# A change to a kernel

A Trainium2 kernel in Tile. Each change is traced through the code before it is run; then its result is given, and at the end why.

## The inputs

From the reference program:

~~~python
D_MODEL = 2048
BATCH = 1
SEQ = 256
DEPTH = 2
CHUNK = 64
N_META = 16
D_FF = 4 * D_MODEL
MIX_WIDTH = D_MODEL
POOL_WIDTH = MIX_WIDTH // 2
POOL_WINDOWS = (2, 4, 8, 16)
POOL_GROUP = POOL_WIDTH // len(POOL_WINDOWS)
SSM_WIDTH = MIX_WIDTH - POOL_WIDTH
SSM_GROUP_CH = 16
SSM_GROUPS = SSM_WIDTH // SSM_GROUP_CH
SSM_STATE = 64
DT_MIN = 0.001
DT_MAX = 0.1
HEAD_DIM = 128
N_HEADS = D_MODEL // HEAD_DIM
N_KV_HEADS = 4
KV_GROUP = N_HEADS // N_KV_HEADS
IDX_HEADS = 16
IDX_DIM = 64
ROPE_THETA = 500000.0
ROPE_FRAC = 4
TOPK_MAX = 256
Q_BLOCK = 128
EPS = 1e-6
N_EVEN = (DEPTH + 1) // 2
N_ODD = DEPTH // 2
Q_W = N_HEADS * HEAD_DIM
KV_W = N_KV_HEADS * HEAD_DIM
IQ_W = IDX_HEADS * IDX_DIM
C_IN_WIDTH = Q_W + 2 * KV_W + IQ_W + IDX_DIM + IDX_HEADS
kernel_name = 'hybrid_pool_s5_dsa_block'
_drawn_inputs = setup_inputs
def setup_inputs(seed: int = 0) -> dict:
    key = jax.random.key(seed)
    ks = jax.random.split(key, 24)
    f32 = jnp.float32
    def nrm(k, shape, s):
        return jax.random.normal(k, shape, f32) * s
    n_idx = jnp.arange(SSM_STATE, dtype=f32)
    return {
        'x': nrm(ks[0], (BATCH, SEQ, D_MODEL), 1.0),
        'meta': nrm(ks[1], (N_META, D_MODEL), 1.0),
        'norm_g': 1.0 + nrm(ks[2], (DEPTH, 4, D_MODEL), 0.02),
        'ab_w_in': nrm(ks[3], (N_EVEN, D_MODEL, MIX_WIDTH), D_MODEL ** -0.5),
        'pool_w': nrm(ks[4], (N_EVEN, len(POOL_WINDOWS), POOL_GROUP, POOL_GROUP), POOL_GROUP ** -0.5),
        'pool_scale': 1.0 + nrm(ks[5], (N_EVEN, POOL_WIDTH), 0.02),
        's5_lambda_re': -0.5 + nrm(ks[6], (N_EVEN, SSM_GROUPS, SSM_STATE), 0.01),
        's5_lambda_im': math.pi * n_idx + nrm(ks[7], (N_EVEN, SSM_GROUPS, SSM_STATE), 0.01),
        's5_log_dt': jax.random.uniform(ks[8], (N_EVEN, SSM_GROUPS), f32, math.log(DT_MIN), math.log(DT_MAX)),
        's5_b_re': nrm(ks[9], (N_EVEN, SSM_GROUPS, SSM_STATE, SSM_GROUP_CH), (2.0 * SSM_GROUP_CH) ** -0.5),
        's5_b_im': nrm(ks[10], (N_EVEN, SSM_GROUPS, SSM_STATE, SSM_GROUP_CH), (2.0 * SSM_GROUP_CH) ** -0.5),
        's5_c_re': nrm(ks[11], (N_EVEN, SSM_GROUPS, SSM_GROUP_CH, SSM_STATE), (2.0 * SSM_STATE) ** -0.5),
        's5_c_im': nrm(ks[12], (N_EVEN, SSM_GROUPS, SSM_GROUP_CH, SSM_STATE), (2.0 * SSM_STATE) ** -0.5),
        's5_d': nrm(ks[13], (N_EVEN, SSM_GROUPS, SSM_GROUP_CH), 1.0),
        's5_w_glu': nrm(ks[14], (N_EVEN, SSM_WIDTH, SSM_WIDTH), SSM_WIDTH ** -0.5),
        'ab_w_out': nrm(ks[15], (N_EVEN, MIX_WIDTH, D_MODEL), MIX_WIDTH ** -0.5),
        'c_w_in': nrm(ks[16], (N_ODD, D_MODEL, C_IN_WIDTH), D_MODEL ** -0.5),
        'c_w_out': nrm(ks[17], (N_ODD, Q_W, D_MODEL), Q_W ** -0.5),
        'mlp_w1': nrm(ks[18], (DEPTH, D_MODEL, D_FF), D_MODEL ** -0.5),
        'mlp_w2': nrm(ks[19], (DEPTH, D_FF, D_MODEL), D_FF ** -0.5),
    }
def setup_inputs(seed=0):
    import zlib
    import numpy as np
    out = dict(_drawn_inputs(seed))
    spreads = {}
    factors = {}
    for name, (base, spread) in spreads.items():
        noise = np.random.default_rng([zlib.crc32(name.encode()), seed]).standard_normal(out[name].shape)
        drawn = base * np.exp(spread * noise) if base else spread * noise
        out[name] = __import__('jax').numpy.asarray(drawn.astype(out[name].dtype))
    for name, factor in factors.items():
        out[name] = (out[name] * factor).astype(out[name].dtype)
    return out
~~~

## The kernel

This version passes the check below. Parts that the changes do not touch are left out, as marked.

~~~python
import math
from contextlib import ExitStack
import numpy as np
import concourse.bass as bass
import concourse.tile as tile
from concourse import mybir
F32 = mybir.dt.float32
F32R = mybir.dt.float32r
I32 = mybir.dt.int32
AF = mybir.ActivationFunctionType
ALU = mybir.AluOpType
AX = mybir.AxisListType.X
MULT, ADD, SUB, MAX = ALU.mult, ALU.add, ALU.subtract, ALU.max
T = 272
D = 2048
META = 16
CHUNK = 64
EPS = 1e-6
NCH = 16
WINDOWS = (2, 4, 8, 16)
L = 8
NK = T // L
NUNIT = 8
TOPK = 64
NH = 16
HD = 128
NEG = -3.0e38
MASKED = 1.0e30
MAGIC = 12582912.0
N_HALF = 684
def f32split(x, bits):
# ... lines 32 to 39 stand in the diff
        self.marks = []
    def mark(self, label):
        self.marks.append((label, self.last.ins.name))
    def next(self, what, size=1024):
        nc, i = self.nc, len(self.plan)
        self.plan.append(what)
        if i % 2 == 0:
            self.tile = self.raw.tile([128, 2048], F32, name="wraw")
            if i >= 8:
                nc.sync.dma_start(out=self.tile, in_=self.wall[i // 2])
        half = slice((i % 2) * 1024, (i % 2) * 1024 + 1024)
# ... lines 51 to 58 stand in the diff
def build(ctx, nc, tc, A, out, dbg=None, stop=None):
    vec, act, pe, sp, pool = nc.vector, nc.scalar, nc.tensor, nc.sync, nc.gpsimd
    sq = nc.gpsimd
    dbg = dbg or (lambda name, ap: None)
    keep = ctx.enter_context(tc.tile_pool(name="keep", bufs=1))
# ... lines 64 to 76 stand in the diff
    def load_h(q):
        sp.dma_start(out=h[q // 2][:, (q % 2) * 4:(q % 2) * 4 + 4, :], in_=A["hT"][:, 4 * q:4 * q + 4, :])
    load_h(0)
# ... lines 80 to 93 stand in the diff
        vec.scalar_tensor_tensor(out=out, in0=in0, scalar=scalar, in1=in1, op0=op0, op1=op1)
    def tsc(out, in0, s1, s2, op0, op1=None):
        if op1 is None:
            vec.tensor_scalar(out=out, in0=in0, scalar1=s1, scalar2=None, op0=op0)
        else:
            vec.tensor_scalar(out=out, in0=in0, scalar1=s1, scalar2=s2, op0=op0, op1=op1)
    def copy(out, in_, scale=1.0):
        act.activation(out=out, in_=in_, func=AF.Copy, scale=scale)
    def split(hi, lo, src):
        copy(hi, src)
        tt(lo, src, hi.bitcast(F32), SUB)
    def three(o, wh, wl, ah, al, first, last):
# ... lines 106 to 162 stand in the diff
        return hi, lo
    def acts(hl, t0=0, n=None):
        hi, lo = hl
        n = n or T - t0
        return lambda c: (hi[c // 8][:, c % 8, t0:t0 + n], lo[c // 8][:, c % 8, t0:t0 + n])
    def normed_split(layer, i, c, hl, t0=0):
        hi, lo = hl[0][c // 8][:, c % 8, t0:], hl[1][c // 8][:, c % 8, t0:]
# ... lines 170 to 178 stand in the diff
            tt(hx(c, t0), hx(c, t0), t[:, :n], ADD)
# ... lines 180 to 226 stand in the diff
        kd = dram.tile([NUNIT, 128, 15 * 16], F32, name="kd")
        qd = dram.tile([NUNIT, 128, 1024], F32, name="qd")
        lam = mx.tile([128, 3, 32], F32, name="lam")
        U = mx.tile([128, 64, NK], F32, name="U")
        S = mx.tile([128, NK, 64], F32, name="S")
        un = resid.tile([128, 8, T], F32, name="acc")
# ... lines 233 to 239 stand in the diff
            if q == 0:
                sp.dma_start(out=ident, in_=A["ident"])
                sp.dma_start(out=lam, in_=A["lam"])
                box["ps"] = ps1()
            for c in range(4 * q, 4 * q + 4):
                normed_split(0, 0, c, a)
            for c in range(4 * q, 4 * q + 4):
                x = tmp.tile([128, T], F32, name="sq", tag="t1", bufs=4)
                act.activation(out=x, in_=hx(c), func=AF.Square)
                for i in range(4):
                    pe.matmul(out=box["ps"][:w, i:i + 1], lhsT=x[:, i * w:i * w + w], rhs=ones[:, 0:1],
                              start=c == 0 and i == 0, stop=c == NCH - 1, skip_group_check=True)
            if q == 3:
# ... lines 253 to 278 stand in the diff
        up = resid.tile([128, 8, T], F32, name="acc")
# ... lines 280 to 286 stand in the diff
        psc = mx.tile([128, 8], F32, name="psc")
        sq.dma_start(out=psc, in_=A["pscale"])
        yp = [apool.tile([128, 8, T], F32R, name="a") for _ in range(2)]
        wp = None
        for g, win in enumerate(WINDOWS):
            u = up[:, 2 * g:2 * g + 2, :]
            cur, sh = u, 1
            while sh < win:
                nxt = tmp.tile([128, 2, T], F32, name="win", tag="t2", bufs=4)
                copy(nxt[:, :, :sh], cur[:, :, :sh])
# ... lines 297 to 307 left out
            pt = pt2()
# ... lines 309 to 313 left out
            for m in range(2):
                c = 2 * g + m
                copy(yp[0][:, c, :], pt[:, m, :T], scale=psc[:, c:c + 1])
                stt(yp[1][:, c, :], pt[:, m, :T], psc[:, c:c + 1], yp[0][:, c, :].bitcast(F32), MULT, SUB)
        dbg("yp_hi", yp[0].bitcast(F32))
        st.mark("pool_w")
        g2 = resid.tile([128, 8, T], F32, name="h")
        gl = [apool.tile([128, 8, T], F32R, name="a") for _ in range(2)]
        outs = y_out(mx, pw, st_tile, U, S, YI, qd, gl, g2)
        for _ in tabs:
            pass
        mix = [resid.tile([128, 8, T], F32, name="acc") for _ in range(2)]
        yget = lambda c: (yp[0][:, c, :], yp[1][:, c, :])
# ... lines 327 to 333 stand in the diff
        dbg("g2", g2)
        ys = [apool.tile([128, 8, T], F32R, name="a") for _ in range(2)]
        gget = lambda c: (gl[0][:, c, :], gl[1][:, c, :])
# ... lines 337 to 363 stand in the diff
        def t(dt=F32, w=32):
            if (n[0] % 1024) + w > 1024:
                n[0] += 1024 - n[0] % 1024
            x = space[n[0] // 1024][:, n[0] % 1024:n[0] % 1024 + w]
            n[0] += w
            return x.bitcast(dt) if dt != F32 else x
        def accurate_exp(x):
            k, r, p, ki, e = t(), t(), t(), t(I32), t()
            tsc(k, x, 1.0 / math.log(2.0), MAGIC, MULT, ADD)
            tsc(k, k, MAGIC, None, SUB)
# ... lines 374 to 452 left out
        vec.reciprocal(out=den, in_=den)
# ... lines 454 to 467 left out
        pr, pi = (t(w=288).rearrange("p (a m) -> p a m", m=9) for _ in range(2))
# ... lines 469 to 473 left out
        for m in (1, 2, 4):
# ... lines 475 to 483 left out
            tt(pi[:, :, o], xr, bi, MULT)
            tt(w, xi, br, MULT)
            tt(pi[:, :, o], pi[:, :, o], w, ADD)
        ard = mx.tile([128, 32, 2, 9], F32, name="ard")
        aix = mx.tile([128, 32, 2, 9], F32, name="aix")
        for i in range(2):
            vec.tensor_copy(ard[:, :, i, :], pr)
        vec.tensor_copy(aix[:, :, 0, :], pi)
        tsc(aix[:, :, 1, :], pi, -1.0, None, MULT)
        return f1, f2, ard, aix
# ... lines 494 to 506 stand in the diff
            f2u = f2[:, 4 * i:4 * i + 4, :].rearrange("p a r -> p (a r)")[:, :, None].to_broadcast([128, 8, 16])
            x1 = mx.tile([128, 8, 16], F32, name="x1", bufs=2)
            x2 = mx.tile([128, 8, 16], F32, name="x2", bufs=2)
            tt(x1, b, f1u, MULT)
            tt(x2, bs, f2u, MULT)
            tt(x1, x1, x2, ADD)
            copy(x2.rearrange("p (a r) c -> p a r c", r=2), x1.rearrange("p (a r) c -> p a r c", r=2)[:, :, ::-1, :])
            ad = ard[:, 4 * i:4 * i + 4].rearrange("p a r m -> p (a r) m")
            ax = aix[:, 4 * i:4 * i + 4].rearrange("p a r m -> p (a r) m")
            qf, wf = st_tile("q"), st_tile("w")
            q, w = (x.rearrange("p (a j c) -> p a j c", a=8, j=8) for x in (qf, wf))
# ... lines 518 to 540 stand in the diff
            p4, w4 = (x.rearrange("p (a j c) -> p a j c", a=8, j=8) for x in (p, w))
            tt(p4, ad[:, :, 8:0:-1][:, :, :, None].to_broadcast(sh), x1[:, :, None, :].to_broadcast(sh), MULT)
# ... lines 543 to 552 stand in the diff
                    x = 2 * (g // 2) + ri
                    o = 64 * (g % 2)
                    pe.matmul(out=ps[o:o + 64, NK * x:NK * x + NK], lhsT=m1[:, 128 * x + o:128 * x + o + 64],
                              rhs=U[:, 8 * i + g, :], start=True, stop=True)
            copy(S[:, :, 8 * i:8 * i + 8].rearrange("p k x -> p x k"),
                 ps[:, :8 * NK].rearrange("p (x k) -> p x k", k=NK))
        def toeplitz(p):
            tz = mx.tile([128, 2, 8, 128], F32, name="tz")
            src = kd[2 * p:2 * p + 2].rearrange("u (g c) x -> c (u g) x", c=16)
# ... lines 562 to 565 left out
        def inside(p, tz):
            for u in range(2):
                i = 2 * p + u
                py = ps1()
# ... lines 570 to 585 left out
                yield
        inside(3, tz)
    def y_out(mx, pw, st_tile, U, S, YI, qd, gl, g2):
        a8, x8 = pw[2][:, :, :, 8], pw[3][:, :, :, 8]
        qs = {}
# ... lines 591 to 615 stand in the diff
                pe.transpose(pd[:, NK * j:NK * j + NK], yt[:, j].rearrange("p g c -> p (g c)"), ident[:NK, :NK])
            y = tmp.tile([128, T], F32, name="y", tag="t1", bufs=4)
            copy(y.rearrange("p (k j) -> p j k", j=L), pd[:, :T].rearrange("p (j k) -> p j k", j=L))
            w = tmp.tile([128, T], F32, name="w", tag="t1", bufs=4)
            act.activation(out=w, in_=y, func=AF.Square)
            tsc(w, w, 0.044715, 1.0, MULT, ADD)
            tt(w, w, y, MULT)
            act.activation(out=w, in_=w, func=AF.Tanh, scale=math.sqrt(2.0 / math.pi))
            stt(g2[:, i, :], w, 1.0, y, ADD, MULT)
            copy(gl[0][:, i, :], g2[:, i, :], scale=0.5)
            stt(gl[1][:, i, :], g2[:, i, :], 0.5, gl[0][:, i, :].bitcast(F32), MULT, SUB)
        for k in range(1, NK - 1):
            hp = S[:, k - 1, :].rearrange("p (a r) -> p a r", r=2)
            hk = S[:, k, :].rearrange("p (a r) -> p a r", r=2)
            w1 = mx.tile([128, 32, 2], F32, name="w1", bufs=2)
            w2 = mx.tile([128, 32, 2], F32, name="w2", bufs=2)
# ... lines 632 to 647 left out
            if i % 2:
                yield
        turn(NUNIT - 1)
    def mixer1(a, at):
        aget = acts(a)
# ... lines 653 to 665 stand in the diff
        KI = slot[:, 6 * T:7 * T]
        V = at.tile([128, 3, 512], F32, name="V")
        rk = at.tile([32, 4, T], F32, name="rk", tag="xs", bufs=2)
        sp.dma_start(out=rk, in_=A["rope_k"])
# ... lines 670 to 689 stand in the diff
        for x in range(2):
            hi, lo = st.next(("c_in", 1024 * x, 8, 4096, 80), 640)
            for i in range(8):
                ah, al = aget(8 * x + i)
                three(pt[:80, :T], hi[:, 80 * i:80 * i + 80], lo[:, 80 * i:80 * i + 80], ah, al,
                      x == 0 and i == 0, x == 1 and i == 7)
        tt(KI[0:64], pt[0:64, :T], rb[0:64], MULT)
        tt(KI[64:80], pt[64:80, :T], rb[64:80], MULT)
        pt, = linear("c_in", [3], range(16), aget, T, col0=2048)
        kv_out(3, pt)
        sw = at.tile([32, 4, T], F32, name="sw", tag="xs", bufs=2)
        vec.stream_shuffle(out=sw, in_=K[0:32], mask=[(i + 16) % 32 for i in range(32)])
# ... lines 702 to 705 left out
        vec.stream_shuffle(out=sk, in_=KI[0:32], mask=[(i + 8) % 16 if i < 16 else i for i in range(32)])
# ... lines 707 to 715 left out
        def queries(col, hd, r0, nh):
            pt = pt2()
            for q in range(8):
                if q in (2, 4, 6):
                    yield
                hi, lo = st.next(("c_in", 256 * q, 2, col, 512))
                for i in range(2):
                    ah, al = aget(2 * q + i)
# ... lines 724 to 735 left out
            x1, x2 = v[:, :, :, 0:half], v[:, :, :, half:2 * half]
# ... lines 737 to 745 left out
        QI = resid.tile([128, 8, T], F32, name="acc")
        for g in range(2):
            *_, x = queries(3072 + 512 * g, 64, 16, 8)
            for p in range(2):
                pq = ps1()
                for i in range(2):
                    for t in range(2):
                        pe.transpose(pq[:, 256 * i + 128 * t:256 * i + 128 * t + 128],
                                     x[:, t, 128 * (2 * p + i):128 * (2 * p + i) + 128], ident)
                copy(QI[:, 4 * g + 2 * p:4 * g + 2 * p + 2, :256], pq.rearrange("p (i q) -> p i q", i=2))
        st.mark("kv+idx")
# ... lines 757 to 769 stand in the diff
                    stt(sc[:, t, :n], rl[:, t, :n], wi[:, t, hh:hh + 1], sc[:, t, :n], MULT, ADD)
        mk = tmp.tile([128, 2, T], F32, name="mk", tag="t2", bufs=4)
        sp.dma_start(out=mk, in_=A["mask"])
        wk = tmp.tile([128, 2, T], F32, name="wk", tag="t2", bufs=4)
        for t in range(2):
# ... lines 775 to 777 left out
            src = s
            for r in range(TOPK // 8):
# ... lines 780 to 782 left out
                src = w
            tt(s, w, s, ALU.is_equal)
            tsc(s, s, -MASKED, None, MULT)
        ao = [[at.tile([128, 256], F32R, name=f"ao{y}", tag="ao", bufs=32) for y in range(2)] for _ in range(NH)]
        qts = {}
        def project(g):
            for x in queries(512 * g, 128, 0, 4):
                yield
            for i in range(4):
                pq = ps1()
                for t in range(2):
                    pe.transpose(pq[:, 128 * t:128 * t + 128], x[:, t, 128 * i:128 * i + 128], ident)
                qt = at.tile([128, 256], F32, name="qt", bufs=5)
                copy(qt, pq[:, :256])
# ... lines 797 to 825 stand in the diff
            pe.matmul(out=po[:, 128:256], lhsT=V[:, 1, o], rhs=p0[:, 256:384], start=False, stop=False)
            pe.matmul(out=po[:, 0:128], lhsT=V[:16, 1, o], rhs=p1[:, 0:128], start=False, stop=False)
            pe.matmul(out=po[:, 128:256], lhsT=V[:16, 2, o], rhs=p1[:, 128:256], start=False, stop=True)
            hi, lo = ao[hh]
            copy(hi, po[:, :256])
            tt(lo, po[:, :256], hi.bitcast(F32), SUB)
        for _ in project(0):
            pass
        for g in range(4):
            nxt = project(g + 1) if g < 3 else iter(())
            for i in range(4):
                next(nxt, None)
                attend(4 * g + i)
            for _ in nxt:
# ... lines 840 to 855 stand in the diff
        if c % 4 == 3:
# ... lines 857 to 880 stand in the diff
    r = x.reshape((g // 2, 2 * n) + x.shape[2:])
    return np.moveaxis(r, 1, 0)
def layouts(x):
    f = np.float32
    o = {}
    tok = np.concatenate([x["meta"], x["x"][0]], 0)
    o["hT"] = np.ascontiguousarray(tok.T.reshape(NCH, 128, T).transpose(1, 0, 2))
    o["gT"] = np.ascontiguousarray(x["norm_g"].reshape(2, 4, NCH, 128).transpose(3, 0, 1, 2))
# ... lines 889 to 893 left out
    bc = np.stack([np.stack(v, 2) for v in ((br, bi), (bi, br), (cr, ci), (ci, cr))], 1)
    bc = bc.reshape(128, 4, NUNIT, 8, 16).transpose(2, 0, 1, 3, 4)
    o["bc"] = np.ascontiguousarray(bc)
    dk = np.zeros((16, NUNIT, 8, 16), f)
# ... lines 898 to 940 left out
def pack(plan, x):
    m = matrices(x)
    wall = np.zeros(((len(plan) + 1) // 2, 128, 2, 1024), np.float32)
# ... lines 944 to 949 left out
def kernel(**inputs):
# ... lines 951 to 956 left out
    A = {k: nc.dram_tensor(k, v.shape, F32, kind="ExternalInput").ap() for k, v in arrays.items()}
    A["wall"] = nc.dram_tensor("wall", (N_HALF // 2, 128, 2048), F32, kind="ExternalInput").ap()
# ... lines 959 to 966 left out
~~~

## The check

Each version is built for the chip and then run in the instruction-level simulator with its race detector on. The run must end, and the outputs must be finite and agree with the reference within bounds. A version can fail by a data race, a semaphore race, a deadlock, NaN or inf, wrong values, a read of memory that it has not written, or a refusal by the build. The simulator fills memory that was never written with NaN and refuses most reads of bytes that still belong to an earlier tile. Tile gives a tile its slot at its first write; tiles of one tag take their slots in the order in which the code first writes them, while other ready work may be reordered; a deadlock over slots is found when the kernel is built. The race detector takes semaphore waits and drains, with what follows from them, as order. Queue order serves between TensorE's matmuls and transposes, except in the row-tile case below; on another engine it does not order a compute instruction's write after an earlier compute instruction's read, whatever the distance. It also counts as data races, when nothing orders them, two engines on one PSUM bank and 32-partition quadrant, reads included; two matmuls from different row tiles of one tiling mode into one bank and quadrant; and two Pool instructions in which different Q7 cores both read or both write the same 16 partitions, the cores being counted from each operand's start partition. A wait on an engine's compute instruction covers its earlier compute instructions. Most reads of SBUF or PSUM bytes last written under another tensor's name are refused, padding included.

## Change 1, to the kernel above

~~~diff
--- before.py
+++ after.py
@@ -32,8 +32,8 @@
     m, e = math.frexp(x)
     return math.ldexp(math.floor(m * 2 ** bits) / 2 ** bits, e)
 class Stream:
-    def __init__(self, nc, wall, raw, hl):
-        self.nc, self.wall, self.raw, self.hl = nc, wall, raw, hl
+    def __init__(self, nc, wall, raw):
+        self.nc, self.wall, self.raw, self.hl = nc, wall, raw, None
         self.plan = []
         self.tile = None
         self.last = None
@@ -51,8 +51,8 @@
         src = self.tile[:, half]
         if i < 8:
             nc.sync.dma_start(out=src, in_=self.wall[i // 2][:, half])
-        hi = self.hl.tile([128, 1024], F32R, name="whi")
-        lo = self.hl.tile([128, 1024], F32R, name="wlo")
+        hi = self.hl.tile([128, 1024], F32R, name="whi", bufs=self.bufs)
+        lo = self.hl.tile([128, 1024], F32R, name="wlo", bufs=self.bufs)
         nc.scalar.activation(out=hi[:, :size], in_=src[:, :size], func=AF.Copy)
         nc.vector.tensor_tensor(out=lo[:, :size], in0=src[:, :size], in1=hi[:, :size].bitcast(F32), op=SUB)
         return hi, lo
@@ -64,13 +64,12 @@
     resid = ctx.enter_context(tc.tile_pool(name="resid", bufs=2))
     apool = ctx.enter_context(tc.tile_pool(name="apool", bufs=4))
     wr = ctx.enter_context(tc.tile_pool(name="wr", bufs=2))
-    whl = ctx.enter_context(tc.tile_pool(name="whl", bufs=6))
     small = ctx.enter_context(tc.tile_pool(name="small", bufs=3))
     tmp = ctx.enter_context(tc.tile_pool(name="tmp", bufs=4))
     mm = ctx.enter_context(tc.tile_pool(name="mm", bufs=2, space=bass.MemoryType.PSUM))
-    sd = ctx.enter_context(tc.tile_pool(name="sd", bufs=2, space=bass.MemoryType.PSUM))
+    sd = ctx.enter_context(tc.tile_pool(name="sd", bufs=4, space=bass.MemoryType.PSUM))
     dram = ctx.enter_context(tc.tile_pool(name="dram", bufs=1, space=bass.MemoryType.DRAM))
-    st = Stream(nc, A["wall"], wr, whl)
+    st = Stream(nc, A["wall"], wr)
     g_t = keep.tile([128, 2, 4, NCH], F32, name="g_t")
     sp.dma_start(out=g_t, in_=A["gT"])
     h = [resid.tile([128, 8, T], F32, name="h") for _ in range(2)]
@@ -80,14 +79,23 @@
     ident = keep.tile([128, 128], F32, name="ident")
     ones = keep.tile([128, 128], F32, name="ones")
     vec.memset(ones, 1.0)
+    eps = keep.tile([128, 1], F32, name="eps")
+    vec.memset(eps, EPS)
     def hx(c, t0=0):
         return h[c // 8][:, c % 8, t0:]
     def pt2():
         return mm.tile([128, 2, 512], F32, name="mm")
-    def sd2():
-        return sd.tile([128, 2, 512], F32, name="sd")
     def ps1():
-        return sd2()[:, 0, :]
+        return sd.tile([128, 512], F32, name="sd")
+    class Pair:
+        def __init__(self, wide):
+            self.t = [pt2()] if wide else [ps1(), ps1()]
+        def m(self, i):
+            return self.t[0][:, i, :] if len(self.t) == 1 else self.t[i]
+        def spans(self, n):
+            if len(self.t) == 1:
+                return [(0, 2, self.t[0][:, :, :n])]
+            return [(i, 1, x[:, None, :n]) for i, x in enumerate(self.t)]
     def tt(out, in0, in1, op):
         vec.tensor_tensor(out=out, in0=in0, in1=in1, op=op)
     def stt(out, in0, scalar, in1, op0, op1):
@@ -106,57 +114,75 @@
         pe.matmul(out=o, lhsT=wh, rhs=ah, start=first, stop=False)
         pe.matmul(out=o, lhsT=wh, rhs=al, start=False, stop=False)
         st.last = pe.matmul(out=o, lhsT=wl, rhs=ah, start=False, stop=last)
-    def linear(name, groups, kcs, actf, n, row0=0, col0=0, before=None):
-        pts = [pt2() if i < 2 else sd2() for i in range(len(groups))]
+    def linear(name, groups, kcs, actf, n, row0=0, col0=0, before=None, m_outer=False):
+        pts = [Pair(i < 2) for i in range(len(groups))]
         nq = len(kcs) // 4
+        def product(pt, w, q, i, m):
+            s = slice(i * 256 + m * 128, i * 256 + m * 128 + 128)
+            three(pt.m(m)[:, :n], w[0][:, s], w[1][:, s], *actf(kcs[4 * q + i]),
+                  q == 0 and i == 0, q == nq - 1 and i == 3)
+        ws = []
         for q in range(nq):
             if before:
                 before(q)
-            for gi, g in enumerate(groups):
-                hi, lo = st.next((name, row0 + q * 512, 4, col0 + g * 256, 256))
+            for pt, g in zip(pts, groups):
+                w = st.next((name, row0 + q * 512, 4, col0 + g * 256, 256))
+                ws.append(w)
                 for i in range(4):
-                    ah, al = actf(kcs[4 * q + i])
-                    for m in range(2):
-                        s = slice(i * 256 + m * 128, i * 256 + m * 128 + 128)
-                        three(pts[gi][:, m, :n], hi[:, s], lo[:, s], ah, al,
-                              q == 0 and i == 0, q == nq - 1 and i == 3)
+                    for m in range(1 if m_outer else 2):
+                        product(pt, w, q, i, m)
+        if m_outer:
+            for q in range(nq):
+                for i in range(4):
+                    product(pts[0], ws[q], q, i, 1)
         return pts
-    def rstd_of(acc, w, t0=0, n=4):
-        ps = ps1()
-        for i in range(n):
-            pe.matmul(out=ps[:w, i:i + 1], lhsT=acc[:, t0 + i * w:t0 + i * w + w], rhs=ones[:, 0:1],
-                      start=True, stop=True)
-        return rstd_from(ps, w, n)
+    class Sums:
+        def __init__(self, n, late=2):
+            self.n, self.late, self.squares = n, late, []
+            self.acc = small.tile([128, T], F32, name="sqacc", bufs=2)
+        def add(self, c, src):
+            n = self.n
+            if c == 0:
+                act.activation(out=self.acc[:, :n], in_=src, func=AF.Square)
+                return
+            sq = tmp.tile([128, T], F32, name="sq", tag="t1", bufs=4)
+            act.activation(out=sq[:, :n], in_=src, func=AF.Square)
+            if c < NCH - self.late:
+                tt(self.acc[:, :n], self.acc[:, :n], sq[:, :n], ADD)
+            else:
+                self.squares.append(sq)
+        def rstd(self, w, t0=0, runs=4):
+            ps = ps1()
+            parts = [self.acc] + self.squares
+            for j, x in enumerate(parts):
+                for i in range(runs):
+                    pe.matmul(out=ps[:w, i:i + 1], lhsT=x[:, t0 + i * w:t0 + i * w + w], rhs=ones[:, 0:1],
+                              start=j == 0 and i == 0, stop=j == len(parts) - 1, skip_group_check=True)
+            return rstd_from(ps, w, runs)
+        def bcast(self):
+            w = self.n // 4
+            return bcast(self.rstd(w), w)
+        def keep(self):
+            return keep_bcast(self.rstd(self.n // 4), self.n // 4)
     def rstd_from(ps, w, n=4):
         v, s, r, t = (small.tile([128, 4], F32, name=x)[:w, :n] for x in ("nv", "ns", "nr", "nt"))
+        act.activation(out=s, in_=ps[:w, :n], func=AF.Sqrt, bias=eps[:w], scale=1.0 / D)
         tsc(v, ps[:w, :n], 1.0 / D, EPS, MULT, ADD)
-        act.activation(out=s, in_=v, func=AF.Sqrt)
         vec.reciprocal(out=r, in_=s)
         stt(t, r, -0.5, r, MULT, MULT)
         tt(t, t, v, MULT)
         stt(r, t, 1.5, r, ADD, MULT)
         return r
     def bcast(r, w):
-        dg = small.tile([128, 4, w], F32, name="dg", tag="dg", bufs=1)[:w]
-        tt(dg, ident[:w, None, :w].to_broadcast([w, 4, w]), r[:, :, None].to_broadcast([w, 4, w]), MULT)
         ps = ps1()
-        pe.matmul(out=ps[:, :4 * w], lhsT=ones[:w, :], rhs=dg.rearrange("p a b -> p (a b)"), start=True, stop=True)
+        for i in range(4):
+            pe.matmul(out=ps[:, w * i:w * i + w], lhsT=r[:, i:i + 1].to_broadcast([w, 128]), rhs=ident[:w, :w],
+                      start=True, stop=True)
         return ps[:, :4 * w]
-    def new_acc():
-        return small.tile([128, T], F32, name="sqacc", bufs=2)
-    def sum_sq(acc, src, c, n):
-        if c == 0:
-            act.activation(out=acc[:, :n], in_=src, func=AF.Square)
-        else:
-            sq = tmp.tile([128, T], F32, name="sq", tag="t1", bufs=4)
-            act.activation(out=sq[:, :n], in_=src, func=AF.Square)
-            tt(acc[:, :n], acc[:, :n], sq[:, :n], ADD)
     def keep_bcast(r, w):
         o = small.tile([128, T], F32, name="rb", bufs=2)
         copy(o[:, :4 * w], bcast(r, w))
         return o
-    def keep_rstd(acc, n):
-        return keep_bcast(rstd_of(acc, n // 4), n // 4)
     def act_tiles():
         hi = [apool.tile([128, 8, T], F32R, name="a") for _ in range(2)]
         lo = [apool.tile([128, 8, T], F32R, name="a") for _ in range(2)]
@@ -170,9 +196,9 @@
         g = g_t[:, layer, i, c:c + 1]
         copy(hi, hx(c, t0), scale=g)
         stt(lo, hx(c, t0), g, hi.bitcast(F32), MULT, SUB)
-    def residual(layer, i, mix, acc, t0, after):
+    def residual(layer, i, mix, sums, t0, after):
         n = T - t0
-        b = bcast(rstd_of(acc, n // 4), n // 4)
+        b = sums.bcast()
         for c in range(NCH):
             t = tmp.tile([128, T], F32, name="rt", tag="t1", bufs=4)
             stt(t[:, :n], mix(c), g_t[:, layer, i, c:c + 1], b, MULT, MULT)
@@ -180,47 +206,50 @@
             after(c)
     def mlp(layer, a, t0, hpool):
         n = T - t0
-        acc = new_acc()
         aget = acts(a, t0, n)
         r = None
+        sums = Sums(n, 0)
         facc = [resid.tile([128, 8, T], F32, name="acc") for _ in range(2)]
         def fx(c):
             return facc[c // 8][:, c % 8, :n]
-        oacc = new_acc()
+        osums = Sums(n)
         w1, w2 = f"w1_{layer}", f"w2_{layer}"
+        def squares(q):
+            for c in range(4 * q - 4, 4 * q):
+                sums.add(c, hx(c, t0))
         for b in range(4):
             fh = [hpool.tile([128, 8, T], F32R, name="f") for _ in range(2)]
             fl = [hpool.tile([128, 8, T], F32R, name="f") for _ in range(2)]
             sets = [[0, 1, 2]] + [[g] for g in range(3, 8)] if b == 0 else [[g] for g in range(8)]
             for gs in sets:
-                pts = linear(w1, gs, range(16), aget, n, col0=b * 2048)
+                pts = linear(w1, gs, range(16), aget, n, col0=b * 2048, before=squares if r is None else None)
                 if r is None:
-                    for c in range(NCH):
-                        sum_sq(acc, hx(c, t0), c, n)
-                    r = keep_rstd(acc, n)
+                    squares(4)
+                    r = sums.keep()
                 for g, pt in zip(gs, pts):
-                    c = 2 * g
-                    rl = tmp.tile([128, 2, T], F32, name="rl", tag="t2", bufs=4)
-                    stt(rl[:, :, :n], pt[:, :, :n], 0.0, r[:, None, :n].to_broadcast([128, 2, n]), MAX, MULT)
-                    act.activation(out=rl[:, :, :n], in_=rl[:, :, :n], func=AF.Square)
-                    hi = fh[c // 8][:, c % 8:c % 8 + 2, :n]
-                    lo = fl[c // 8][:, c % 8:c % 8 + 2, :n]
-                    split(hi, lo, rl[:, :, :n])
+                    for m, k, x in pt.spans(n):
+                        c = 2 * g + m
+                        rl = tmp.tile([128, 2, T], F32, name="rl", tag="t2", bufs=4)[:, :k, :n]
+                        stt(rl, x, 0.0, r[:, None, :n].to_broadcast([128, k, n]), MAX, MULT)
+                        act.activation(out=rl, in_=rl, func=AF.Square)
+                        split(fh[c // 8][:, c % 8:c % 8 + k, :n], fl[c // 8][:, c % 8:c % 8 + k, :n], rl)
             st.mark(f"w1 {b}")
             fget = acts((fh, fl), 0, n)
             for g in range(8):
-                pt, = linear(w2, [g], range(16), fget, n, row0=b * 2048)
+                last = b == 3 and g == 7
+                pt, = linear(w2, [g], range(16), fget, n, row0=b * 2048, m_outer=last)
                 c = 2 * g
                 o = facc[c // 8][:, c % 8:c % 8 + 2, :n]
-                if b == 0:
-                    copy(o, pt[:, :, :n])
-                else:
-                    tt(o, o, pt[:, :, :n], ADD)
-                if b == 3:
-                    for m in range(2):
-                        sum_sq(oacc, fx(c + m), c + m, n)
+                for m, k, x in [(0, 1, pt.m(0)[:, None, :n]), (1, 1, pt.m(1)[:, None, :n])] if last else pt.spans(n):
+                    if b == 0:
+                        copy(o[:, m:m + k], x)
+                    else:
+                        tt(o[:, m:m + k], o[:, m:m + k], x, ADD)
+                    if b == 3:
+                        for i in range(m, m + k):
+                            osums.add(c + i, fx(c + i))
             st.mark(f"w2 {b}")
-        return fx, oacc
+        return fx, osums
     def mixer0(mx):
         a = act_tiles()
         aget = acts(a)
@@ -233,7 +262,7 @@
         w = T // 4
         box = {}
         def st_tile(name):
-            return mx.tile([128, 1024], F32, name=name, tag="st", bufs=4)
+            return mx.tile([128, 1024], F32, name=name, tag="st", bufs=6)
         def prepare(q):
             if q < 3:
                 load_h(q + 1)
@@ -253,26 +282,27 @@
                 box["rb"] = keep_bcast(rstd_from(box["ps"], w), w)
         def u_out(gs, pts):
             for g, pt in zip(gs, pts):
-                tt(un[:, 2 * g:2 * g + 2, :], pt[:, :, :T], rb[:, None, :].to_broadcast([128, 2, T]), MULT)
+                for m, k, x in pt.spans(T):
+                    tt(un[:, 2 * g + m:2 * g + m + k, :], x, rb[:, None, :].to_broadcast([128, k, T]), MULT)
         def u_in(i):
-            pa = sd2()
-            for j in range(L):
-                pe.transpose(pa[:NK, j // 4, (j % 4) * 128:(j % 4) * 128 + 128], un[:, i, j::L], ident)
             ut = st_tile("ut")[:NK].rearrange("p (g j c) -> p j g c", g=8, j=L)
             for x in range(2):
-                copy(ut[:, 4 * x:4 * x + 4], pa[:NK, x, :].rearrange("p (j g c) -> p j g c", j=4, g=8))
+                pa = ps1()
+                for j in range(4):
+                    pe.transpose(pa[:NK, 128 * j:128 * j + 128], un[:, i, 4 * x + j::L], ident)
+                copy(ut[:, 4 * x:4 * x + 4], pa[:NK, :].rearrange("p (j g c) -> p j g c", j=4, g=8))
             ut = ut.rearrange("p j g c -> p g j c")
             pb = ps1()
             for g in range(8):
                 pe.transpose(pb[:, NK * g:NK * g + NK], ut[:, g].rearrange("p j c -> p (j c)"), ident[:NK, :NK])
             copy(U[:, 8 * i:8 * i + 8, :], pb[:, :8 * NK].rearrange("p (g k) -> p g k", k=NK))
-        gs = [0, 1, 2]
+        gs = [0, 1]
         pts = linear("ab_in", gs, range(16), aget, T, col0=1024, before=prepare)
         rb = box["rb"]
         u_out(gs, pts)
         pw = ssm_powers(mx, lam, st_tile)
-        pts = linear("ab_in", [3], range(16), aget, T, col0=1024)
-        u_out([3], pts)
+        for g in (2, 3):
+            u_out([g], linear("ab_in", [g], range(16), aget, T, col0=1024))
         st.mark("in_ssm")
         YI = resid.tile([128, 64, NK], F32, name="h")
         tabs = ssm_tables(mx, pw, st_tile, u_in, U, S, YI, kd, qd)
@@ -280,7 +310,7 @@
         for g in range(4):
             next(tabs)
             pt, = linear("ab_in", [g], range(16), aget, T)
-            tt(up[:, 2 * g:2 * g + 2, :], pt[:, :, :T], rb[:, None, :].to_broadcast([128, 2, T]), MULT)
+            tt(up[:, 2 * g:2 * g + 2, :], pt.t[0][:, :, :T], rb[:, None, :].to_broadcast([128, 2, T]), MULT)
         st.mark("in_pool")
         rc = mx.tile([128, 4, 16], F32, name="rc")
         sq.dma_start(out=rc, in_=A["rcount"])
@@ -327,7 +357,7 @@
         for g in range(8):
             next(outs, None)
             pt, = linear("ab_out", [g], range(8), yget, T)
-            copy(mix[g // 4][:, (2 * g) % 8:(2 * g) % 8 + 2, :], pt[:, :, :T])
+            copy(mix[g // 4][:, (2 * g) % 8:(2 * g) % 8 + 2, :], pt.t[0][:, :, :T])
         for _ in outs:
             pass
         st.mark("out1")
@@ -337,27 +367,29 @@
         for gs in ([0, 1, 2], [3]):
             pts = linear("glu", gs, range(8), gget, T)
             for g, pt in zip(gs, pts):
-                w2 = tmp.tile([128, 2, T], F32, name="rl", tag="t2", bufs=4)
-                act.activation(out=w2, in_=pt[:, :, :T], func=AF.Tanh, scale=0.5)
-                stt(w2, w2, 1.0, g2[:, 2 * g:2 * g + 2, :], ADD, MULT)
-                hi, lo = (y[:, 2 * g:2 * g + 2, :] for y in ys)
-                copy(hi, w2, scale=0.25)
-                stt(lo, w2, 0.25, hi.bitcast(F32), MULT, SUB)
+                for m, k, x in pt.spans(T):
+                    c = slice(2 * g + m, 2 * g + m + k)
+                    w2 = tmp.tile([128, 2, T], F32, name="rl", tag="t2", bufs=4)[:, :k]
+                    act.activation(out=w2, in_=x, func=AF.Tanh, scale=0.5)
+                    stt(w2, w2, 1.0, g2[:, c, :], ADD, MULT)
+                    hi, lo = (y[:, c, :] for y in ys)
+                    copy(hi, w2, scale=0.25)
+                    stt(lo, w2, 0.25, hi.bitcast(F32), MULT, SUB)
         dbg("ys_hi", ys[0].bitcast(F32))
         st.mark("glu")
         h[:] = [resid.tile([128, 8, T], F32, name="h") for _ in range(2)]
         for q in range(4):
             load_h(q)
-        macc = new_acc()
+        sums = Sums(T)
         yget2 = lambda c: (ys[0][:, c - 8, :], ys[1][:, c - 8, :])
         for g in range(8):
-            pt, = linear("ab_out", [g], range(8, 16), yget2, T, row0=1024)
+            pt, = linear("ab_out", [g], range(8, 16), yget2, T, row0=1024, m_outer=g == 7)
             o = mix[g // 4][:, (2 * g) % 8:(2 * g) % 8 + 2, :]
-            tt(o, o, pt[:, :, :T], ADD)
             for m in range(2):
-                sum_sq(macc, o[:, m, :], 2 * g + m, T)
+                tt(o[:, m, :], o[:, m, :], pt.m(m)[:, :T], ADD)
+                sums.add(2 * g + m, o[:, m, :])
         st.mark("out2")
-        return (lambda c: mix[c // 8][:, c % 8, :]), macc
+        return (lambda c: mix[c // 8][:, c % 8, :]), sums
     def ssm_powers(mx, lam, st_tile):
         space = [st_tile("pwa"), st_tile("pwb")]
         n = [0]
@@ -494,13 +526,15 @@
     def ssm_tables(mx, pw, st_tile, u_in, U, S, YI, kd, qd):
         f1, f2, ard, aix = pw
         kp = [mx.tile([128, 15 * 16], F32, name=f"kp{i}") for i in range(2)]
-        for x in kp:
-            pool.memset(x[:, :112], 0.0)
+        xb = [mx.tile([128, 8, 2, 16], F32, name=f"xb{i}") for i in range(2)]
+        for i in range(2):
+            pool.memset(kp[i][:, :112], 0.0)
+            pool.memset(xb[i], 0.0)
         sh = [128, 8, 8, 16]
         def first(i):
-            bc = mx.tile([128, 4, 8, 16], F32, name="bc")
+            bc = mx.tile([128, 4, 8, 16], F32, name="bc", bufs=2)
             sp.dma_start(out=bc, in_=A["bc"][i])
-            dk = mx.tile([16, 128], F32, name="dk")
+            dk = mx.tile([16, 128], F32, name="dk", bufs=2)
             sp.dma_start(out=dk, in_=A["dk"][:, i, :])
             b, bs, c, cw = (bc[:, x] for x in range(4))
             f1u = f1[:, 4 * i:4 * i + 4, :].rearrange("p a r -> p (a r)")[:, :, None].to_broadcast([128, 8, 16])
@@ -518,23 +552,22 @@
             tt(q, ad[:, :, 0:8, None].to_broadcast(sh), c[:, :, None, :].to_broadcast(sh), MULT)
             tt(w, ax[:, :, 0:8, None].to_broadcast(sh), cw[:, :, None, :].to_broadcast(sh), MULT)
             tt(qf, qf, wf, SUB)
-            sq.dma_start(out=qd[i], in_=qf)
-            kts = mx.tile([128, 4, 2, 16], F32, name="kts")
-            kt = sd2()
-            for x in range(4):
+            for g in range(2):
+                copy(xb[i % 2][64 * g:64 * g + 64, :, g, :], x1[64 * g:64 * g + 64])
+            kt = ps1()
+            for a in range(4):
                 for ri in range(2):
-                    for g in range(2):
-                        s = slice(64 * g, 64 * g + 64)
-                        pe.matmul(out=kt[:, g, 16 * x:16 * x + 16],
-                                  lhsT=q[s, 2 * x + ri].rearrange("p l c -> p (l c)"),
-                                  rhs=x1[s, 2 * x + ri, :], start=ri == 0, stop=ri == 1)
-            copy(kts.rearrange("p x g c -> p g x c"), kt[:, :, :64].rearrange("p g (x c) -> p g x c", c=16))
-            kts = kts.rearrange("p x g c -> p (x g c)")
+                    x = 2 * a + ri
+                    pe.matmul(out=kt[:, 32 * a:32 * a + 32], lhsT=qf[:, 128 * x:128 * x + 128],
+                              rhs=xb[i % 2][:, x].rearrange("p g c -> p (g c)"), start=ri == 0, stop=ri == 1)
+            kts = mx.tile([128, 128], F32, name="kts", bufs=2)
+            copy(kts, kt[:, :128])
+            act.dma_start(out=qd[i], in_=qf)
             tt(kts[:16, :], kts[:16, :], dk, ADD)
             kt2 = ps1()
             pe.transpose(kt2[:, :128], kts, ident)
             copy(kp[i % 2][:, 112:240], kt2[:, :128])
-            sq.dma_start(out=kd[i], in_=kp[i % 2])
+            act.dma_start(out=kd[i], in_=kp[i % 2])
             return x1, x2, ad, ax
         def second(i, x1, x2, ad, ax):
             p, w = st_tile("p"), st_tile("w")
@@ -543,10 +576,12 @@
             tt(w4, ax[:, :, 8:0:-1][:, :, :, None].to_broadcast(sh), x2[:, :, None, :].to_broadcast(sh), MULT)
             tt(p, p, w, ADD)
             m1 = st_tile("m1")
-            pm = sd2()
-            for y in range(8):
-                pe.transpose(pm[:, y // 4, 128 * (y % 4):128 * (y % 4) + 128], p[:, 128 * y:128 * y + 128], ident)
-            copy(m1, pm.rearrange("p a b -> p (a b)"))
+            for x in range(2):
+                pm = ps1()
+                for y in range(4):
+                    o = 512 * x + 128 * y
+                    pe.transpose(pm[:, 128 * y:128 * y + 128], p[:, o:o + 128], ident)
+                copy(m1[:, 512 * x:512 * x + 512], pm)
             ps = ps1()
             for g in range(8):
                 for ri in range(2):
@@ -591,25 +626,30 @@
         def load(i):
             qs[i] = st_tile("qq")
             sq.dma_start(out=qs[i], in_=qd[i])
+        hb = [mx.tile([128, 8, 2, NK - 1], F32, name=f"hb{i}") for i in range(2)]
+        for x in hb:
+            pool.memset(x, 0.0)
         def carry(i):
-            py = sd2()
-            for x in range(4):
+            x = hb[i % 2]
+            for g in range(2):
+                s = slice(64 * g, 64 * g + 64)
+                copy(x[s, :, g, :], S[s, 0:NK - 1, 8 * i:8 * i + 8].rearrange("p k x -> p x k"))
+            py = ps1()
+            w = 2 * (NK - 1)
+            for a in range(4):
                 for ri in range(2):
-                    y = 2 * x + ri
-                    for g in range(2):
-                        s = slice(64 * g, 64 * g + 64)
-                        pe.matmul(out=py[:, g, NK * x:NK * x + NK - 1], lhsT=qs[i][s, 128 * y:128 * y + 128],
-                                  rhs=S[s, 0:NK - 1, 8 * i + y], start=ri == 0, stop=ri == 1)
-            yv = YI[:, 8 * i:8 * i + 8, 1:].rearrange("p (x g) k -> p g x k", g=2)
-            for g in range(2):
-                tt(yv[:, g], yv[:, g], py[:, g, :4 * NK].rearrange("p (x k) -> p x k", k=NK)[:, :, :NK - 1], ADD)
+                    y = 2 * a + ri
+                    pe.matmul(out=py[:, w * a:w * a + w], lhsT=qs[i][:, 128 * y:128 * y + 128],
+                              rhs=x[:, y].rearrange("p g k -> p (g k)"), start=ri == 0, stop=ri == 1)
+            yv = YI[:, 8 * i:8 * i + 8, 1:]
+            tt(yv, yv, py[:, :4 * w].rearrange("p (g k) -> p g k", k=NK - 1), ADD)
         def turn(i):
-            pc = sd2()
-            for g in range(8):
-                pe.transpose(pc[:NK, g // 4, (g % 4) * 128:(g % 4) * 128 + 128], YI[:, 8 * i + g, :], ident)
             yt = st_tile("yt")[:NK].rearrange("p (j g c) -> p g j c", g=8, j=L)
             for x in range(2):
-                copy(yt[:, 4 * x:4 * x + 4], pc[:NK, x, :].rearrange("p (g j c) -> p g j c", g=4, j=8))
+                pc = ps1()
+                for g in range(4):
+                    pe.transpose(pc[:NK, 128 * g:128 * g + 128], YI[:, 8 * i + 4 * x + g, :], ident)
+                copy(yt[:, 4 * x:4 * x + 4], pc[:NK, :].rearrange("p (g j c) -> p g j c", g=4, j=8))
             yt = yt.rearrange("p g j c -> p j g c")
             pd = ps1()
             for j in range(L):
@@ -653,13 +693,15 @@
         scale = HD ** -0.5
         nkeys = (META + 128, T)
         gs = [0, 1, 2]
-        pts = linear("c_in", gs, range(16), aget, T, col0=2048)
-        acc = new_acc()
-        for c in range(NCH):
-            sum_sq(acc, hx(c), c, T)
-        rb = keep_rstd(acc, T)
+        sums = Sums(T, 0)
+        def squares(q):
+            for c in range(4 * q - 4, 4 * q):
+                sums.add(c, hx(c))
+        pts = linear("c_in", gs, range(16), aget, T, col0=2048, before=squares)
+        squares(4)
+        rb = sums.keep()
         rq = small.tile([128, 2], F32, name="rq", bufs=1)
-        vec.tensor_copy(rq, rstd_of(acc, 128, META, 2))
+        vec.tensor_copy(rq, sums.rstd(128, META, 2))
         slot = resid.tile([128, 8 * T], F32, name="acc")
         K = slot[:, :4 * T].rearrange("p (h t) -> p h t", h=4)
         bias = slot[:, 4 * T:6 * T].rearrange("p (q t) -> p q t", q=2)
@@ -670,20 +712,21 @@
         rp = at.tile([128, 2, 2, 24], F32, name="rp")
         sp.dma_start(out=rp, in_=A["rope_q"])
         def kv_out(g, pt):
-            rbb = rb[:, None, :].to_broadcast([128, 2, T])
-            if g < 2:
-                tt(K[:, 2 * g:2 * g + 2, :], pt[:, :, :T], rbb, MULT)
-                return
-            vt = tmp.tile([128, 2, T], F32, name="vt", tag="t2", bufs=4)
-            tt(vt, pt[:, :, :T], rbb, MULT)
-            for m in range(2):
-                pv = ps1()
-                for c in range(3):
-                    n = min(128, T - 128 * c)
-                    pe.transpose(pv[:n, 128 * c:128 * c + 128], vt[:, m, 128 * c:128 * c + n], ident)
-                o = 256 * (g - 2) + 128 * m
-                copy(V[:, 0:2, o:o + 128], pv[:, 0:256].rearrange("p (c d) -> p c d", c=2))
-                copy(V[:16, 2, o:o + 128], pv[:16, 256:384])
+            for m, k, x in pt.spans(T):
+                rbb = rb[:, None, :].to_broadcast([128, k, T])
+                if g < 2:
+                    tt(K[:, 2 * g + m:2 * g + m + k, :], x, rbb, MULT)
+                    continue
+                vt = tmp.tile([128, 2, T], F32, name="vt", tag="t2", bufs=4)[:, :k]
+                tt(vt, x, rbb, MULT)
+                for i in range(k):
+                    pv = ps1()
+                    for c in range(3):
+                        n = min(128, T - 128 * c)
+                        pe.transpose(pv[:n, 128 * c:128 * c + 128], vt[:, i, 128 * c:128 * c + n], ident)
+                    o = 256 * (g - 2) + 128 * (m + i)
+                    copy(V[:, 0:2, o:o + 128], pv[:, 0:256].rearrange("p (c d) -> p c d", c=2))
+                    copy(V[:16, 2, o:o + 128], pv[:16, 256:384])
         for g, pt in zip(gs, pts):
             kv_out(g, pt)
         pt = pt2()[:, 0, :]
@@ -757,13 +800,13 @@
         sc = bias
         for hh in range(16):
             s = slice(64 * (hh % 2), 64 * (hh % 2) + 64)
-            pi = sd2()
             rl = tmp.tile([128, 2, T], F32, name="rl", tag="t2", bufs=4)
             for t in range(2):
                 n = nkeys[t]
-                pe.matmul(out=pi[:, t, :n], lhsT=QI[s, hh // 2, 128 * t:128 * t + 128], rhs=KI[s, :n],
+                pi = ps1()
+                pe.matmul(out=pi[:, :n], lhsT=QI[s, hh // 2, 128 * t:128 * t + 128], rhs=KI[s, :n],
                           start=True, stop=True)
-                act.activation(out=rl[:, t, :n], in_=pi[:, t, :n], func=AF.Relu)
+                act.activation(out=rl[:, t, :n], in_=pi[:, :n], func=AF.Relu)
                 if hh == 0:
                     tsc(sc[:, t, :n], rl[:, t, :n], wi[:, t, 0:1], None, MULT)
                 else:
@@ -797,29 +840,30 @@
                 qts[4 * g + i] = qt
         def attend(hh):
             qt, kv = qts[hh], hh // 4
-            pl = sd2()
             lg = tmp.tile([128, 2, T], F32, name="lg", tag="t2", bufs=4)
             sm = small.tile([128, 2, 4], F32, name="sm")
             for t in range(2):
                 n = nkeys[t]
                 x = lg[:, t, :n]
-                pe.matmul(out=pl[:, t, :n], lhsT=qt[:, 128 * t:128 * t + 128], rhs=K[:, kv, :n], start=True, stop=True)
-                vec.tensor_tensor_reduce(out=x, in0=pl[:, t, :n], in1=bias[:, t, :n], scale=1.0, scalar=NEG,
+                pl = ps1()
+                pe.matmul(out=pl[:, :n], lhsT=qt[:, 128 * t:128 * t + 128], rhs=K[:, kv, :n], start=True, stop=True)
+                vec.tensor_tensor_reduce(out=x, in0=pl[:, :n], in1=bias[:, t, :n], scale=1.0, scalar=NEG,
                                          op0=ADD, op1=MAX, accum_out=sm[:, t, 0:1])
                 tsc(sm[:, t, 1:2], sm[:, t, 0:1], -scale, None, MULT)
                 act.activation(out=x, in_=x, func=AF.Exp, bias=sm[:, t, 1:2], scale=scale, accum_out=sm[:, t, 2:3])
                 vec.reciprocal(out=sm[:, t, 3:4], in_=sm[:, t, 2:3])
                 tsc(x, x, sm[:, t, 3:4], None, MULT)
-            pp = sd2()
-            for t in range(2):
-                pe.transpose(pp[:, 0, 128 * t:128 * t + 128], lg[:, t, 0:128], ident)
-            pe.transpose(pp[:, 0, 256:384], lg[:, 1, 128:256], ident)
-            pe.transpose(pp[:16, 1, 0:128], lg[:, 0, 128:144], ident)
-            pe.transpose(pp[:16, 1, 128:256], lg[:, 1, 256:272], ident)
             p0 = tmp.tile([128, 384], F32, name="p0", tag="t2", bufs=4)
             p1 = at.tile([16, 256], F32, name="p1")
-            copy(p0, pp[:, 0, :384])
-            copy(p1, pp[:16, 1, :256])
+            pp = ps1()
+            for t in range(2):
+                pe.transpose(pp[:, 128 * t:128 * t + 128], lg[:, t, 0:128], ident)
+            pe.transpose(pp[:, 256:384], lg[:, 1, 128:256], ident)
+            copy(p0, pp[:, :384])
+            pp = ps1()
+            pe.transpose(pp[:16, 0:128], lg[:, 0, 128:144], ident)
+            pe.transpose(pp[:16, 128:256], lg[:, 1, 256:272], ident)
+            copy(p1, pp[:16, :256])
             po = ps1()
             o = slice(128 * kv, 128 * kv + 128)
             pe.matmul(out=po[:, 0:256], lhsT=V[:, 0, o], rhs=p0[:, 0:256], start=True, stop=False)
@@ -840,16 +884,16 @@
                 pass
         st.mark("attn")
         mix = [resid.tile([128, 8, T], F32, name="acc") for _ in range(2)]
-        macc = new_acc()
+        sums = Sums(256)
         for g in range(8):
-            pt, = linear("c_out", [g], range(16), lambda c: ao[c], 256)
+            pt, = linear("c_out", [g], range(16), lambda c: ao[c], 256, m_outer=g == 7)
             c = 2 * g
-            o = mix[c // 8][:, c % 8:c % 8 + 2, :256]
-            copy(o, pt[:, :, :256])
             for m in range(2):
-                sum_sq(macc, o[:, m, :], c + m, 256)
+                o = mix[c // 8][:, c % 8 + m, :256]
+                copy(o, pt.m(m)[:, :256])
+                sums.add(c + m, o)
         st.mark("c_out")
-        return (lambda c: mix[c // 8][:, c % 8, :256]), macc
+        return (lambda c: mix[c // 8][:, c % 8, :256]), sums
     def to_next(layer, i, a, t0=0):
         return lambda c: normed_split(layer, i, c, a, t0)
     def store(c):
@@ -857,24 +901,28 @@
             x = h[c // 8]
             sp.dma_start(out=out[:, c - 3:c + 1, :], in_=x[:, c % 8 - 3:c % 8 + 1, META:])
     with tc.tile_pool(name="mx", bufs=1) as mx:
-        mix, macc = mixer0(mx)
+        st.hl, st.bufs = mx, 4
+        mix, sums = mixer0(mx)
     a = act_tiles()
-    residual(0, 1, mix, macc, 0, to_next(0, 2, a))
+    residual(0, 1, mix, sums, 0, to_next(0, 2, a))
     with tc.tile_pool(name="hp", bufs=4) as hp:
-        f, facc = mlp(0, a, 0, hp)
+        st.hl, st.bufs = hp, 8
+        f, sums = mlp(0, a, 0, hp)
     a = act_tiles()
-    residual(0, 3, f, facc, 0, to_next(1, 0, a))
+    residual(0, 3, f, sums, 0, to_next(1, 0, a))
     dbg("h2a", h[0])
     dbg("h2b", h[1])
     with tc.tile_pool(name="at", bufs=1) as at:
-        mix, macc = mixer1(a, at)
+        st.hl, st.bufs = at, 6
+        mix, sums = mixer1(a, at)
     a = act_tiles()
-    residual(1, 1, mix, macc, META, to_next(1, 2, a, META))
+    residual(1, 1, mix, sums, META, to_next(1, 2, a, META))
     dbg("h3a", h[0])
     dbg("h3b", h[1])
     with tc.tile_pool(name="hp", bufs=4) as hp:
-        f, facc = mlp(1, a, META, hp)
-    residual(1, 3, f, facc, META, store)
+        st.hl, st.bufs = hp, 8
+        f, sums = mlp(1, a, META, hp)
+    residual(1, 3, f, sums, META, store)
     return st
 def pair_layout(x):
     g, n = x.shape[:2]
~~~

### Trace

1. The hunks, in the diff's order.
- Stream: weight tiles come from a settable `self.hl`, with `bufs=self.bufs`.
- Pools: `whl` goes; `sd` becomes four one-bank slots; `eps` is added.
- `Pair`: one two-bank `mm` tile or two `sd` banks.
- `linear`: gains `m_outer` and keeps `ws`.
- `Sums`: replaces `rstd_of`, `new_acc`, `sum_sq` and `keep_rstd`.
- `rstd_from`: Sqrt reads PSUM with bias `eps`. `bcast`: four matmuls with a broadcast stationary operand.
- `mlp`: squares run from `before=`. The last w2 group is `m_outer`.
- mixer0: `st` has 6 buffers; `u_in`, group lists, glu and out2 are reshaped.
- ssm: `xb`, `hb`, doubled `bc`/`dk`/`kts`, stores moved to `act.dma_start`, PSUM tiles halved.
- mixer1: squares in `before=`; `kv_out` goes by `spans`; indexer and attention on single banks.
- Tail: `st.hl, st.bufs` set per pool.

2. Does a weight tile exist before its pool? `st.hl, st.bufs = mx, 4` stands before `mixer0(mx)`, and each later pool sets both before its first `next`. `m_outer` keeps nq pairs alive: out2 has 8 kcs, so 2 of 4; w2 has 16, so 4 of 8; c_out 4 of 6. No extra pair is requested while they are held, so that suspicion is spent.

3. PSUM count: `mm` is 2 × 2 banks and `sd` is 4 × 1, eight in all. With three groups the third `Pair` holds two `sd` banks. `sums.keep()` then takes one for `rstd` and one for `bcast`, which is four. The next `ps1` waits for the `rstd` bank, whose readers precede it. In mixer0 `box["ps"]` is one bank beside two `mm` pairs. No cycle over slots appears here.

4. SBUF in the mx phase, in bytes. Added: st 8192, bc 2048, dk 512, kts 512, xb 2048, hb 2 × 2112 = 4224, eps 32: 17568. Removed: weights 12 to 8 tiles, 16384, and dg 1088: 17472. Net +96.
The printed total is as follows. Outside mx: keep 1568, resid 34816, apool 34816, wr 16384, small 4864, tmp 13056, sum 105504. In mx: weights 32768, st 24576, lam 384, U and S 17408, rc and psc 288, x1 and x2 2048, ard and aix 4608, kp 1920, xb 2048, bc 4096, dk 1024, kts 1024, tz 8192, hb 4224, w1 and w2 1024, sum 105632; f1 and f2, if tiles of 256 each, bring it to 106144. Together 211648 against the about 208 KiB usable that the Trainium skill's SBUF page gives. Some allocations stand in left-out lines, so the total is not fully formed; the growth of 96 is small. The hp phase is 105504 + 34816 + 65536 = 205856, which fits.

5. `bcast`: out[m, n] = sum over k of r[k, i] · ident[k, n] = r[n, i], over 4 × 68 = 272 columns. Each `start=True` clears bits and not data, as the Trainium skill's PSUM page states, and each column group is a single finished matmul. The values stand.

6. `Sums.rstd`: `start=j == 0 and i == 0` clears the bank once. Columns 1 to 3 then find clear bits and overwrite; j = 1 and 2 accumulate. Only the covered rows `ps[:w]` are read. Inside the method `bcast(...)` resolves to the function of `build`, because class scope is skipped. This closes.

7. `Sums.add` in mixer0's out2: g = 0, m = 0 gives c = 0, and `act.activation(out=self.acc[:, :n]...)` writes the accumulator. c = 1 to 13 add to it, and 14 and 15 are kept as two of the four t1 buffers until `rstd`. The accumulator is written before any `tt`.

8. Who writes `acc` first in `mlp`? The callback is
`for c in range(4 * q - 4, 4 * q): sums.add(c, hx(c, t0))`,
and `linear` calls `if before: before(q)` inside `for q in range(nq)`, so q begins at 0.
At q = 0 the range is range(-4, 0), which is not empty: c = -4, -3, -2, -1. At q = 1 it is 0 to 3, at q = 3 it is 8 to 11, and `squares(4)` afterwards gives 12 to 15.
Python accepts the negative indices: -4 // 8 = -1 and -4 % 8 = 4, so `hx(-4)` is `h[-1][:, 4, t0:]`, a valid slice. No exception arises from the index.

9. What does `add(-4, …)` do? `if c == 0` is false, so the branch that initialises is skipped. A `sq` tile gets the square. Then `if c < NCH - self.late` is -4 < 16, true, so
`tt(self.acc[:, :n], self.acc[:, :n], sq[:, :n], ADD)`
runs with `in0=self.acc`. The tile comes from `Sums(n, 0)` in this `mlp` and nothing has written it. All 272 columns are read on 128 partitions.
The slot: tag `sqacc` has two. The mixer's accumulator was the first tile written, so the `mlp` tile takes either the slot nobody has written (NaN fill) or one last written under the mixer's tile. Both reads are refused by the check.

10. Could c = 0 heal it? At q = 1 the Square overwrites `acc[:, :n]`, so the final sum would be right and no wrong value would reach `r`. The four reads come earlier, though, in instructions that are emitted unconditionally; nothing removes them. The finding stands as a read before a write, not as a numeric error.

11. mixer1 has the same callback: `sums = Sums(T, 0)`, `before=squares`, with the same range(-4, 0) at q = 0. mixer0's `prepare(q)` uses `range(4 * q, 4 * q + 4)` and is unaffected.

12. The remaining places. `xb`: `pool.memset` clears both tiles. For g = 0 and 1 the copies fill only partitions 64g to 64g + 63 at column block g, so the zero halves stay zero and the 128-row contraction equals the two former 64-row ones. Column 32a + 16g + c agrees with the earlier x, g, c order.
`hb`: the same shape of argument; 4w = 264 columns, and y = 2a + ri matches the state column 8i + y. The output order (a, g) is group 2a + g, as `YI[:, 8i:8i + 8]` has it.
`act.dma_start(out=qd[i], in_=qf)` is an HWDGE plain copy, which the Trainium skill's DMA page allows from ACT.
`attend`: `pp` is split into two banks, and each copy reads only written ranges, 0:384 and 16 rows by 256.
`rstd_from`: ACT and DVE both read one bank; Tile serialises such a pair.

13. Weighing. Step 9 occurs on every schedule, in the first `mlp`, after mixer0, where nothing in the printed lines fails. The space margin of step 4 is a lesser possibility. NaN met on the way is another name the same event could take, but the bytes read are memory the program has not written. The forecast is that the run stops at the `tt` on an unwritten `sqacc` tile.

Verdict before the run: it reads memory that it has not written, or goes out of bounds (chance of passing: 7 in 100).

### Result

The version read memory that it had not written, or went out of bounds.

~~~text
RuntimeError: Attempt to read data for sbuf tensor sqacc_4316 (id: 508) accessed memory that's uninitialized
~~~

## Trying a fix

Step 9 found it: `sqacc_4316` (id 508) is the accumulator read at `c = -4`, most likely that of the first `mlp`, which runs before `mixer1`. Step 11 names the twin in `mixer1`. Both ranges must be empty at `q = 0`, so both starts are clamped.

~~~diff
--- before.py
+++ after.py
@@ -216,5 +216,5 @@
         w1, w2 = f"w1_{layer}", f"w2_{layer}"
         def squares(q):
-            for c in range(4 * q - 4, 4 * q):
+            for c in range(max(0, 4 * q - 4), 4 * q):
                 sums.add(c, hx(c, t0))
         for b in range(4):
@@ -696,5 +696,5 @@
         sums = Sums(T, 0)
         def squares(q):
-            for c in range(4 * q - 4, 4 * q):
+            for c in range(max(0, 4 * q - 4), 4 * q):
                 sums.add(c, hx(c))
         pts = linear("c_in", gs, range(16), aget, T, col0=2048, before=squares)
~~~

At `q = 0` the range becomes empty; `q = 1` starts at `c = 0`, whose Square writes the accumulator before any add. Chunks 0 to 15 are then counted once each. No tile is added, and four squares per callback site disappear. The build already passed, so space and slots were settled for nearly this program. The remaining risk is a hidden race or wrong value in `mixer1` or the `m_outer` groups, which the stopped run may not have reached. Chance of passing: 86 in 100.

The patched version passed the check.

The patched version passed, so the uninitialized read is gone and `mixer1` and the `m_outer` groups hold in the simulator; it was not run on a chip. The patch cures the fault: it removes the stray squares and additions and adds no order. It gives up nothing of the change, since the squares still run from `before=`. The two hunks were tested together, so the need for the one in `mixer1` rests on the code.

## Why change 1 failed

The deciding rule, that a `tt`'s read of unwritten SBUF is refused even where its value is later discarded, comes from the check. Before the change, `for c in range(NCH)` started at 0, so the Square always wrote the accumulator first. By the code a chip would not give wrong values: at q = 1, c = 0 overwrites the same `acc[:, :n]` before `sums.keep()` reads it. Not run on a chip.

The trace in hindsight. The forecast was right, by the real cause; steps 8 and 9 together decided it, and both hold. The recount agrees: net growth 96 bytes, eight PSUM banks. Step 4 rested partly on left-out lines, the sizes of `f1` and `f2` being assumed. The result settles its doubt, because the build finished and the patched version keeps the same allocations. Step 9 left open whether the slot was unwritten or stale; "uninitialized" points to unwritten, though no message for a stale read is printed to compare. The failing run stopped at its first such read, so the `mixer1` copy in step 11 was likely not reached; the patched version mends it too.

To carry over. When a one-pass loop is split into callbacks that lag by one trip, run the callback at its first index, and check whether a negative Python index slips past the branch that initialises the accumulator.
